# A change to a kernel

A Trainium2 kernel in Tile. Each change is traced through the code before it is run; then its result is given, and at the end why.

## The inputs

From the reference program:

~~~python
D_MODEL = 1024
BATCH = 1
SEQ = 512
DEPTH = 4
N_MIXERS = 3
RMS_EPS = 1e-6
LN_EPS = 1e-5
CONV_WIDTH = 3
SGU_CHUNK = 128
SGU_HALF = 2 * D_MODEL
SGU_GROUPS = 8
SGU_GROUP_DIM = SGU_HALF // SGU_GROUPS
RET_HEADS = 4
RET_QK_DIM = D_MODEL // RET_HEADS
RET_V_DIM = 2 * D_MODEL // RET_HEADS
RET_CHUNK = 128
ROPE_BASE = 10000.0
D_FF = -(-8 * D_MODEL // (3 * 256)) * 256
N_CONV = (DEPTH + 2) // 3
N_SGU = (DEPTH + 1) // 3
N_RET = DEPTH // 3
kernel_name = "hybrid_conv_sgu_retention_trunk"
_drawn_inputs = setup_inputs
def setup_inputs(seed: int = 0) -> dict:
    key = jax.random.key(seed)
    ks = jax.random.split(key, 20)
    f32 = jnp.float32
    nrm = lambda k, shape, scale: jax.random.normal(k, shape, f32) * scale
    D = D_MODEL
    return {
        "x": nrm(ks[0], (BATCH, SEQ, D), 1.0),
        "norm_mix_g": 1.0 + nrm(ks[1], (DEPTH, D), 0.01),
        "norm_ffn_g": 1.0 + nrm(ks[2], (DEPTH, D), 0.01),
        "final_norm_g": 1.0 + nrm(ks[3], (D,), 0.01),
        "conv_w_in": nrm(ks[4], (N_CONV, D, 3 * D), D ** -0.5),
        "conv_w": nrm(ks[5], (N_CONV, CONV_WIDTH, D), CONV_WIDTH ** -0.5),
        "conv_w_out": nrm(ks[6], (N_CONV, D, D), D ** -0.5),
        "sgu_w_in": nrm(ks[7], (N_SGU, D, 2 * SGU_HALF), D ** -0.5),
        "sgu_ln_g": 1.0 + nrm(ks[8], (N_SGU, SGU_HALF), 0.01),
        "sgu_ln_b": nrm(ks[9], (N_SGU, SGU_HALF), 0.01),
        "sgu_w_s": nrm(ks[10], (N_SGU, SGU_GROUPS, SGU_CHUNK, SGU_CHUNK), SGU_CHUNK ** -0.5),
        "sgu_b_s": 1.0 + nrm(ks[11], (N_SGU, SGU_GROUPS, SGU_CHUNK), 0.1),
        "sgu_w_out": nrm(ks[12], (N_SGU, SGU_HALF, D), SGU_HALF ** -0.5),
        "ret_w_in": nrm(ks[13], (N_RET, D, 6 * D), D ** -0.5),
        "ret_w_out": nrm(ks[14], (N_RET, 2 * D, D), (2 * D) ** -0.5),
        "ffn_w_gate": nrm(ks[15], (DEPTH, D, D_FF), D ** -0.5),
        "ffn_w_up": nrm(ks[16], (DEPTH, D, D_FF), D ** -0.5),
        "ffn_w_down": nrm(ks[17], (DEPTH, D_FF, D), D_FF ** -0.5),
    }
def setup_inputs(seed=0):
    import zlib
    import numpy as np
    out = dict(_drawn_inputs(seed))
    spreads = {}
    factors = {'norm_ffn_g': 4.336,
     'final_norm_g': 36.062,
     'sgu_ln_g': 64.0,
     'sgu_ln_b': 64.0,
     'sgu_b_s': 7.499}
    for name, (base, spread) in spreads.items():
        noise = np.random.default_rng([zlib.crc32(name.encode()), seed]).standard_normal(out[name].shape)
        drawn = base * np.exp(spread * noise) if base else spread * noise
        out[name] = __import__('jax').numpy.asarray(drawn.astype(out[name].dtype))
    for name, factor in factors.items():
        out[name] = (out[name] * factor).astype(out[name].dtype)
    return out
~~~

## The kernel

This version passes the check below.

~~~python
import math
from contextlib import ExitStack, contextmanager
from functools import partial
import numpy as np
import concourse.bacc as bacc
import concourse.bass as bass
import concourse.tile as tile
from concourse import mybir
from concourse.bass_utils import run_bass_kernel_spmd
F32 = mybir.dt.float32
F32R = mybir.dt.float32r
AF = mybir.ActivationFunctionType
ALU = mybir.AluOpType
PSUM = bass.MemoryType.PSUM
P = 128
D = 1024
T = 512
DEPTH = 4
NB = D // P
NT = T // P
FF = 2816
NF = FF // P
H = T // 2
FF_PARTS = ((0, 2), (2, 5), (5, 8), (8, 11))
SGU = 2048
GROUPS = 8
HEADS = 4
QK = 256
VD = 512
RMS_EPS = 1e-6
LN_EPS = 1e-5
AHEAD = 2
class Kernel:
    def __init__(self, ctx, tc, a):
        self.tc, self.nc, self.a = tc, tc.nc, a
        pool = lambda name, bufs, **kw: ctx.enter_context(tc.tile_pool(name=name, bufs=bufs, **kw))
        self.const = pool("const", 1)
        self.xp = pool("xp", 1)
        self.opp = pool("opp", 16)
        self.raw = pool("raw", 4)
        self.wp = pool("wp", 4)
        self.tmp = pool("tmp", 3)
        self.mcp = pool("mcp", 4)
        self.small = pool("small", 1)
        self.mm = pool("mm", 6, space=PSUM)
        self.aux = pool("aux", 2, space=PSUM)
        self.chunks, self.ready, self.next = [], {}, 0
        self.late = None
    @contextmanager
    def dense(self):
        with (
            self.tc.tile_pool(name="w7", bufs=4, reuse_waits="tile") as self.w7,
            self.tc.tile_pool(name="sums", bufs=2, reuse_waits="tile") as self.sums,
            self.tc.tile_pool(name="hid", bufs=6, reuse_waits="tile") as self.hid,
            self.tc.tile_pool(name="rp", bufs=1, reuse_waits="tile") as self.rp,
        ):
            yield
    @contextmanager
    def mixed(self):
        with self.tc.tile_pool(name="blk", bufs=30, reuse_waits="tile") as self.blk:
            yield
    def block(self, name, dt=F32):
        return self.blk.tile([P, T], dt, tag="blk", name=name)
    def pair(self, name, dt=F32R):
        return self.opp.tile([P, 2 * T], dt, tag="op", name=name)
    def temp(self, name, width=2 * T):
        return self.tmp.tile([P, width], F32, tag="tmp", name=name)
    def acc(self, name):
        return self.mm.tile([P, T], F32, tag="mm", name=name)
    def plan(self, src, nk, width):
        self.chunks.append((src, nk, width))
    def plan7(self, src):
        self.chunks.append((src, 0, 0))
    def prepare(self, i):
        nc = self.nc
        src, nk, width = self.chunks[i]
        if nk == 0:
            return self.prepare7(i)
        n = nk * width
        raw = self.raw.tile([P, n], F32, tag="raw", name=f"raw{i}")
        nc.sync.dma_start(raw, src)
        h = self.wp.tile([P, n], F32R, tag="h", name=f"wh{i}")
        nc.scalar.copy(h, raw)
        l = self.wp.tile([P, n], F32R, tag="l", name=f"wl{i}")
        nc.vector.tensor_sub(l, raw, h.bitcast(F32))
        return (h.rearrange("p (k m) -> p k m", k=nk), l.rearrange("p (k m) -> p k m", k=nk))
    def prepare7(self, i):
        nc = self.nc
        src = self.chunks[i][0]
        out = [[] for _ in range(8)]
        for half in range(2):
            raw = self.raw.tile([P, NB // 4, 4, P], F32, tag="raw", name=f"raw{i}{half}")
            nc.sync.dma_start(raw, src[half])
            sums = self.sums.tile([P, NB // 4, 4, P], F32, tag="sums", name=f"sums{i}{half}")
            a11, a12, a22, a21 = (raw[:, :, j] for j in range(4))
            s1, s2, s3, s4 = (sums[:, :, j] for j in range(4))
            nc.gpsimd.tensor_add(s1, a21, a22)
            nc.gpsimd.tensor_sub(s2, s1, a11)
            nc.gpsimd.tensor_sub(s4, a12, s2)
            nc.vector.tensor_sub(s3, a11, a21)
            for x, n, first, pool in ((raw, 3, 0, self.w7), (sums, 4, 3, self.wp)):
                h, l = (pool.tile([P, NB // 4, n, P], F32R, tag=part, name=f"w{part}{i}{half}{n}") for part in "hl")
                self.split(x[:, :, :n], h, l)
                for j in range(n):
                    out[first + j] += [(h[:, k, j], l[:, k, j]) for k in range(NB // 4)]
        return out
    def weights(self):
        i = self.next
        for j in range(i, min(i + AHEAD, len(self.chunks))):
            if j not in self.ready and (self.chunks[j][1] or self.chunks[i][1] == 0 or j == i):
                self.ready[j] = self.prepare(j)
        self.next += 1
        return self.ready.pop(i)
    def split(self, src, h, l):
        self.nc.scalar.copy(h, src)
        self.nc.vector.tensor_sub(l, src, h.bitcast(F32))
    def split_block(self, src, name):
        h, l = self.block(name + "h", F32R), self.block(name + "l", F32R)
        self.split(src, h, l)
        return h, l
    def product(self, ps, terms, first=True, last=True, more=False):
        nc = self.nc
        seq = []
        for lh, ll, rh, rl in terms[:-1]:
            seq += [(lh, rh), (lh, rl)]
        seq += [(ll, rh) for lh, ll, rh, rl in terms[:-1]]
        lh, ll, rh, rl = terms[-1]
        seq += [(lh, rh), (lh, rl), (ll, rh)]
        for i, (x, y) in enumerate(seq):
            nc.tensor.matmul(
                ps, x, y, start=first and i == 0, stop=last and i == len(seq) - 1, skip_group_check=more
            )
    def columns(self, name, acts):
        ps = self.acc(name)
        nk = 0
        while nk < len(acts):
            h, l = self.weights()
            n = h.shape[1]
            self.product(
                ps,
                [(h[:, k], l[:, k], acts[nk + k][0], acts[nk + k][1]) for k in range(n)],
                nk == 0,
                nk + n == len(acts),
            )
            nk += n
        return ps
    def columns7(self, name, then):
        nc = self.nc
        w = self.weights()
        c1, c5, c2 = (self.acc(name + n)[:, :H] for n in "152")
        m1, u2, u3, m5 = (self.mcp.tile([P, H], F32, tag="mc", name=name + "m") for i in range(4))
        xs, xt = self.xs, self.xt
        def part(ps, slot, op, at, first):
            at = slice(at * H, (at + 1) * H)
            self.product(
                ps,
                [(*w[slot][k], o[0][:, at], o[1][:, at]) for k, o in enumerate(op)],
                first,
                more=not first,
            )
        y = self.temp(name + "y")
        part(c1, 0, xs, 1, True)
        nc.scalar.copy(m1, c1)
        part(c5, 3, xt, 0, True)
        nc.scalar.copy(m5, c5)
        self.finish()
        part(c1, 4, xt, 1, False)
        nc.scalar.copy(u2, c1)
        part(c2, 1, xs, 3, True)
        nc.vector.tensor_add(y[:, H : 2 * H], c2, m1)
        part(c5, 6, xs, 2, False)
        nc.vector.tensor_add(y[:, :H], c5, u2)
        part(c1, 5, xt, 2, False)
        nc.scalar.copy(u3, c1)
        nc.vector.tensor_add(y[:, 2 * H : 3 * H], m5, u3)
        def end():
            part(c1, 2, xt, 3, False)
            then(y, c1)
        self.late = end
    def finish(self):
        end, self.late = self.late, None
        if end:
            end()
    def rows(self, name, acts):
        out = [self.acc(f"{name}{c}") for c in range(NT)]
        nk = 0
        while nk < len(acts):
            h, l = self.weights()
            n = h.shape[1]
            for c in range(NT):
                t = slice(c * P, (c + 1) * P)
                self.product(
                    out[c],
                    [(acts[nk + k][0][:, t], acts[nk + k][1][:, t], h[:, k], l[:, k]) for k in range(n)],
                    nk == 0,
                    nk + n == len(acts),
                )
            nk += n
        return out
    def squares(self, src):
        nc = self.nc
        sq = self.temp("sq")
        nc.scalar.activation(sq, src, AF.Square)
        if self.sum is None:
            self.sum = self.small.tile([P, T], F32, tag="sum", name="sum", bufs=1)
            nc.gpsimd.tensor_scalar_add(sq[:, T:], sq[:, T:], RMS_EPS * D / P)
            nc.gpsimd.tensor_add(self.sum, sq[:, :T], sq[:, T:])
        else:
            nc.gpsimd.tensor_add(self.sum, self.sum, sq[:, :T])
            nc.gpsimd.tensor_add(self.sum, self.sum, sq[:, T:])
    def rsqrt(self, ps, out, t):
        nc = self.nc
        nc.scalar.sqrt(out, ps)
        nc.vector.reciprocal(out, out)
        nc.vector.tensor_mul(t, out, out)
        nc.vector.scalar_tensor_tensor(t, t, -0.5, ps, ALU.mult, ALU.mult)
        nc.vector.scalar_tensor_tensor(out, t, 1.5, out, ALU.add, ALU.mult)
    def scale_of(self, total, mean, r, t, parts=1):
        ps = self.aux.tile([P, T], F32, tag="aux", name="scale")
        self.nc.tensor.matmul(ps, mean, total, start=True, stop=True)
        for i in range(parts):
            s = slice(i * T // parts, (i + 1) * T // parts)
            self.rsqrt(ps[:, s], r[:, s], t[:, s])
        return r
    def scale_twice(self):
        r = self.rp.tile([P, 2 * T], F32, tag="r", name="r")
        self.scale_of(self.sum, self.mean_d, r[:, :T], r[:, T:])
        self.nc.scalar.copy(r[:, T:], r[:, :T])
        return r
    def scale_of_tokens(self, total, name):
        nc = self.nc
        ps = self.aux.tile([P, NT], F32, tag="aux", name=name + "ps")
        for c in range(NT):
            nc.tensor.matmul(ps[:, c : c + 1], total[:, c * P : (c + 1) * P], self.mean_d[:, :1], start=True, stop=True)
        r = self.small.tile([P, NT], F32, tag="rtok", name=name)
        t = self.small.tile([P, NT], F32, tag="rt", name=name + "t")
        self.rsqrt(ps, r, t)
        return r
    def operand(self, k, g, seven):
        nc = self.nc
        x = self.x[k]
        h, l = self.pair(f"xh{k}"), self.pair(f"xl{k}")
        gm = lambda b: self.gain[:, g * NB + 2 * k + b : g * NB + 2 * k + b + 1]
        self.xs[k] = (h, l)
        if not seven:
            for b in range(2):
                s = slice(b * T, (b + 1) * T)
                nc.scalar.mul(h[:, s], x[:, s], gm(b))
                nc.vector.scalar_tensor_tensor(l[:, s], x[:, s], gm(b), h[:, s].bitcast(F32), ALU.mult, ALU.subtract)
            return
        xg, xt = self.temp("xg"), self.temp("xt")
        for b in range(2):
            nc.scalar.mul(xg[:, b * T : (b + 1) * T], x[:, b * T : (b + 1) * T], gm(b))
        q = lambda t, i: t[:, i * H : (i + 1) * H]
        b12, b11, b22, b21 = (q(xg, i) for i in range(4))
        t1, t2, t3, t4 = (q(xt, i) for i in range(4))
        nc.vector.tensor_sub(t1, b12, b11)
        nc.gpsimd.tensor_sub(t2, b22, t1)
        nc.vector.tensor_sub(t3, b22, b12)
        nc.gpsimd.tensor_sub(t4, b21, t2)
        self.split(xg, h, l)
        th, tl = self.pair(f"th{k}"), self.pair(f"tl{k}")
        self.split(xt, th, tl)
        self.xt[k] = (th, tl)
    def blocks(self):
        return [(h[:, s], l[:, s]) for h, l in self.xs for s in (slice(0, T), slice(T, 2 * T))]
    def leave(self, acts, g, seven=False, final=True):
        nc = self.nc
        if final:
            self.xs, self.xt, self.sum = [None] * (NB // 2), [None] * (NB // 2), None
        self.finish()
        for m in range(NB):
            ps = self.columns("out", acts)
            x = self.x[m // 2]
            s = slice(m % 2 * T, (m % 2 + 1) * T)
            nc.vector.tensor_add(x[:, s], ps, x[:, s])
            if final and m % 2:
                if g is not None:
                    self.operand(m // 2, g, seven)
                self.squares(x)
    def times(self, out, y, c, f):
        nc = self.nc
        n = 3 * H
        nc.vector.tensor_mul(out[:, :n], y[:, :n], f[:, :n])
        nc.vector.tensor_mul(out[:, n:], c, f[:, n:])
    def ffn(self, i, g, seven):
        nc = self.nc
        self.r = None
        for lo, hi in FF_PARTS:
            hid = []
            gate = []
            def gated(y, c):
                if self.r is None:
                    self.r = self.scale_twice()
                self.times(y, y, c, self.r)
                nc.scalar.activation(y, y, AF.Silu)
                nc.vector.tensor_mul(y, y, self.r)
                gate.append(y)
            def upped(y, c):
                self.times(y, y, c, gate.pop())
                h = self.hid.tile([P, 2 * T], F32R, tag="hid", name="hidh")
                l = self.hid.tile([P, 2 * T], F32R, tag="hid", name="hidl")
                self.split(y, h, l)
                hid.extend([(h[:, :T], l[:, :T]), (h[:, T:], l[:, T:])])
            for m in range(lo, hi):
                self.columns7("pg", gated)
                self.columns7("pu", upped)
            self.leave(hid, g, seven, hi == NF // 2)
    def conv(self, j, g, seven):
        nc = self.nc
        self.r = None
        cw = self.conv_w
        for half in range(2):
            acts, got = [], []
            def kept(y, c):
                got.append((y, c))
                if len(got) == 1 and self.r:
                    scaled()
            def scaled():
                (y, c) = got[0]
                self.times(y, y, c, self.r)
                nc.gpsimd.tensor_mul(y, y, self.r)
            def mixed(m, yb, cb):
                if self.r is None:
                    self.r = self.scale_twice()
                    scaled()
                r = self.r
                (yc, _), (yz, cz) = got
                got.clear()
                tap = lambda b, k: cw[:, (j * NB + 2 * m + b) * 3 + k : (j * NB + 2 * m + b) * 3 + k + 1]
                self.times(yc, yz, cz, yc)
                o = yz
                for b in range(2):
                    s = b * T
                    nc.scalar.mul(o[:, s : s + T], yc[:, s : s + T], tap(b, 2))
                    for k in (1, 0):
                        d = 2 - k
                        nc.vector.scalar_tensor_tensor(
                            o[:, s + d : s + T], yc[:, s : s + T - d], tap(b, k), o[:, s + d : s + T], ALU.mult, ALU.add
                        )
                nc.gpsimd.tensor_mul(o, o, r)
                self.times(yb, yb, cb, o)
                h = self.hid.tile([P, 2 * T], F32R, tag="hid", name="yh")
                l = self.hid.tile([P, 2 * T], F32R, tag="hid", name="yl")
                self.split(yb, h, l)
                acts.extend([(h[:, :T], l[:, :T]), (h[:, T:], l[:, T:])])
            for m in range(half * NB // 4, (half + 1) * NB // 4):
                self.columns7("pc", kept)
                self.columns7("pz", kept)
                self.columns7("pb", partial(mixed, m))
            self.leave(acts, g, seven, half == 1)
    def sgu(self, j, g, seven):
        nc, a = self.nc, self.a
        cg = SGU // T
        acts = self.blocks()
        v, rt = [], None
        stats = self.small.tile([P, NT, cg, 6], F32, tag="stats", name="stats")
        for q in range(cg):
            ps = self.rows("pv", acts)
            if rt is None:
                rt = self.scale_of_tokens(self.sum, "rt")
                r = self.scale_of(self.sum, self.mean_d, self.block("r"), self.temp("rs", T))
            v.append([])
            for c in range(NT):
                if c % 2 == 0:
                    two = self.pair("v", F32)
                t = two[:, c % 2 * T : (c % 2 + 1) * T]
                nc.scalar.activation(t, ps[c], AF.Gelu, scale=rt[:, c : c + 1])
                nc.vector.bn_stats(stats[:, c, q], t)
                v[q].append(t)
        mv = self.small.tile([P, NT, 2], F32, tag="mv", name="mv")
        for c in range(NT):
            nc.vector.bn_aggr(mv[:, c], stats[:, c])
        rstd = self.small.tile([P, NT], F32, tag="rstd", name="rstd")
        t = self.small.tile([P, NT], F32, tag="rt", name="rstdt")
        nc.vector.tensor_scalar(mv[:, :, 1], mv[:, :, 1], LN_EPS, None, ALU.add)
        self.rsqrt(mv[:, :, 1], rstd, t)
        for q in range(cg):
            gb = self.temp("gb")
            lg, lb = gb[:, :T], gb[:, T:]
            s = slice(q * T, (q + 1) * T)
            nc.sync.dma_start(lg, a["sgu_ln_g"][j, s].partition_broadcast(P))
            nc.sync.dma_start(lb, a["sgu_ln_b"][j, s].partition_broadcast(P))
            for c in range(NT):
                t = v[q][c]
                nc.vector.tensor_scalar(t, t, mv[:, c, 0:1], rstd[:, c : c + 1], ALU.subtract, ALU.mult)
                nc.gpsimd.tensor_mul(t, t, lg)
                nc.gpsimd.tensor_add(t, t, lb)
        ws, bs = [], []
        for k in range(2):
            w = self.block("ws")
            w4 = w.rearrange("p (g t) -> p g t", t=P)
            nc.sync.dma_start(w4, a["sgu_w_s"][j, :, 4 * k : 4 * k + 4, :])
            nc.gpsimd.affine_select(
                w4, w4, pattern=[[0, 4], [1, P]], compare_op=ALU.is_ge, fill=0.0, base=0, channel_multiplier=-1
            )
            ws.append(w)
            b = self.block("bs")
            nc.sync.dma_start(b, a["sgu_b_s"][j].rearrange("g t -> (g t)")[k * T : (k + 1) * T].partition_broadcast(P))
            bs.append(b)
        for half in range(2):
            us = []
            for m in range(half * NB, half * NB + NB):
                ps = self.columns("pu", acts)
                u = self.temp("u", T)
                nc.vector.tensor_mul(u, ps, r)
                nc.scalar.activation(u, u, AF.Gelu)
                grp = m * P // (SGU // GROUPS)
                at = slice((grp % 4) * P, (grp % 4 + 1) * P)
                col = slice((m % 4) * P, (m % 4 + 1) * P)
                ps = self.acc("ps")
                for c in range(NT):
                    nc.tensor.matmul(
                        ps[:, c * P : (c + 1) * P], v[m // 4][c][:, col], ws[grp // 4][:, at], start=True, stop=True
                    )
                s = self.temp("s", T)
                nc.vector.tensor_add(
                    s.rearrange("p (c t) -> p c t", c=NT),
                    ps.rearrange("p (c t) -> p c t", c=NT),
                    bs[grp // 4][:, at].unsqueeze(1).broadcast_to([P, NT, P]),
                )
                nc.vector.tensor_mul(s, s, u)
                us.append(self.split_block(s, "us"))
            self.leave(us, g, seven, half == 1)
    def retention(self, j, g, seven):
        nc, a = self.nc, self.a
        acts = self.blocks()
        cs = self.pair("cs", F32)
        cos, sin = cs[:, :T], cs[:, T:]
        rr = self.pair("rr", F32)
        nc.sync.dma_start(cos, a["cos"])
        nc.sync.dma_start(sin, a["sin"])
        mean_v = self.block("mean_v")[:, :P]
        nc.gpsimd.memset(mean_v, 1.0 / VD)
        r = rt = None
        y = None
        for hd in range(HEADS):
            rot = []
            for which in ("q", "k"):
                p1 = self.columns(which + "1", acts)
                if r is None:
                    r = self.scale_of(self.sum, self.mean_d, rr[:, :T], rr[:, T:])
                    rt = self.scale_of_tokens(self.sum, "rt")
                    nc.vector.tensor_mul(cos, cos, r)
                    nc.vector.tensor_mul(sin, sin, r)
                p2 = self.columns(which + "2", acts)
                t13, t24 = self.pair("t13", F32), self.temp("t24")
                t1, t3, t2, t4 = t13[:, :T], t13[:, T:], t24[:, :T], t24[:, T:]
                nc.vector.tensor_mul(t1, p1, cos)
                nc.vector.tensor_mul(t2, p2, sin)
                nc.vector.tensor_sub(t1, t1, t2)
                nc.vector.tensor_mul(t3, p2, cos)
                nc.vector.tensor_mul(t4, p1, sin)
                nc.vector.tensor_add(t3, t3, t4)
                h, l = self.pair(which + "h"), self.pair(which + "l")
                self.split(t13, h, l)
                rot.append([(t13[:, s], h[:, s], l[:, s]) for s in (slice(0, T), slice(T, 2 * T))])
            q, k = rot
            pv = self.rows("pv", acts)
            v = []
            for c in range(NT):
                t = self.block("v") if c == NT - 1 else self.temp("v", T)
                nc.scalar.mul(t, pv[c], rt[:, c : c + 1])
                v.append(t if c == NT - 1 else self.split_block(t, "v"))
            dec = self.block("dec")
            nc.sync.dma_start(dec, a["decay"][hd])
            sc = []
            for c in range(NT):
                n = T - c * P
                ps = self.acc("ps")
                key, qry = slice(c * P, (c + 1) * P), slice(c * P, T)
                if c < NT - 1:
                    self.product(
                        ps[:, :n],
                        [(k[b][1][:, key], k[b][2][:, key], q[b][1][:, qry], q[b][2][:, qry]) for b in range(2)],
                    )
                    t = self.temp("s", T)
                else:
                    for b in range(2):
                        nc.tensor.matmul(ps[:, :n], k[b][0][:, key], q[b][0][:, qry], start=b == 0, stop=b == 1)
                    t = self.block("s")
                nc.vector.tensor_mul(t[:, :n], ps[:, :n], dec[:, :n])
                if c < NT - 1:
                    h, l = self.block("sh", F32R), self.block("sl", F32R)
                    nc.scalar.copy(h[:, :n], t[:, :n])
                    nc.vector.tensor_sub(l[:, :n], t[:, :n], h[:, :n].bitcast(F32))
                    sc.append((h, l))
                else:
                    sc.append(t)
            gate = []
            for e in range(VD // P):
                gate.append(self.gate(acts, r))
                if e < VD // P - 2:
                    continue
                for f in range(3) if e == VD // P - 2 else [3]:
                    ps = self.acc("po")
                    col = slice(f * P, (f + 1) * P)
                    for c in range(NT - 1):
                        n = T - c * P
                        self.product(
                            ps[:, c * P :],
                            [(v[c][0][:, col], v[c][1][:, col], sc[c][0][:, :n], sc[c][1][:, :n])],
                            c == 0,
                            False,
                        )
                    nc.tensor.matmul(ps[:, T - P :], v[-1][:, col], sc[-1][:, :P], start=False, stop=True)
                    if f == 0:
                        osum = self.block("osum")
                        nc.scalar.activation(osum, ps, AF.Square)
                        nc.gpsimd.tensor_scalar_add(osum, osum, RMS_EPS * VD / P)
                    else:
                        sq = self.temp("osq", T)
                        nc.scalar.activation(sq, ps, AF.Square)
                        nc.gpsimd.tensor_add(osum, osum, sq)
                    nc.vector.tensor_mul(gate[f], ps, gate[f])
            if y:
                self.leave(y, g, seven, False)
            y = []
            ro = self.scale_of(osum, mean_v, rr[:, T:], self.temp("rs", T))
            for e in range(VD // P):
                nc.vector.tensor_mul(gate[e], gate[e], ro)
                y.append(self.split_block(gate[e], "y"))
        self.leave(y, g, seven)
    def gate(self, acts, r):
        ps = self.columns("pg", acts)
        t = self.block("gate")
        self.nc.vector.tensor_mul(t, ps, r)
        self.nc.scalar.activation(t, t, AF.Silu)
        return t
    def run(self):
        nc, a = self.nc, self.a
        for i in range(DEPTH):
            j, kind = divmod(i, 3)
            if kind == 0:
                for half in range(2):
                    for m in range(half * NB // 4, (half + 1) * NB // 4):
                        for part in (1, 2, 0):
                            self.plan7(a["conv_w_in"][j, part * NB // 2 + m])
                    for m in range(NB):
                        self.plan(a["conv_w_out"][j, m, half], NB // 2, P)
            elif kind == 1:
                for q in range(4):
                    for c in range(4):
                        self.plan(a["sgu_w_v"][j, q, c], 2, T)
                for half in range(2):
                    for m in range(half * NB, half * NB + NB):
                        self.plan(a["sgu_w_u"][j, m], NB, P)
                    for m in range(NB):
                        self.plan(a["sgu_w_out"][j, m, half], NB, P)
            else:
                for hd in range(HEADS):
                    for base in (0, NB):
                        for b in range(2):
                            self.plan(a["ret_w_qk"][j, base + 2 * hd + b], NB, P)
                    for c in range(4):
                        self.plan(a["ret_w_v"][j, hd, c], 2, T)
                    for e in range(4):
                        self.plan(a["ret_w_g"][j, 4 * hd + e], NB, P)
                    if hd:
                        for m in range(NB):
                            self.plan(a["ret_w_out"][j, m, hd - 1], VD // P, P)
                for m in range(NB):
                    self.plan(a["ret_w_out"][j, m, HEADS - 1], VD // P, P)
            for lo, hi in FF_PARTS:
                for m in range(lo, hi):
                    self.plan7(a["ffn_w_gate"][i, m])
                    self.plan7(a["ffn_w_up"][i, m])
                for m in range(NB):
                    self.plan(a["ffn_w_down"][i, m][:, 2 * lo * P : 2 * hi * P], 2 * (hi - lo), P)
        half = NB // 2
        self.x = [self.xp.tile([P, 2 * T], F32, name=f"x{k}") for k in range(half)]
        self.xs, self.xt, self.sum = [None] * half, [None] * half, None
        self.gain = self.const.tile([P, (2 * DEPTH + 1) * NB], F32, name="gain")
        self.conv_w = self.const.tile([P, 2 * NB * 3], F32, name="conv_w")
        for k in range(half):
            nc.scalar.dma_start(
                self.x[k].rearrange("p (b t) -> p b t", b=2),
                a["x"][2 * k * P : 2 * (k + 1) * P, :].rearrange("(b p) t -> p b t", b=2),
            )
            if k == 0:
                nc.scalar.dma_start(self.gain, a["gain"])
        nc.scalar.dma_start(self.conv_w, a["conv_w"])
        self.mean_d = self.const.tile([P, P], F32, name="mean_d")
        nc.gpsimd.memset(self.mean_d, 1.0 / D)
        for k in range(half):
            self.operand(k, 0, True)
        for k in range(half):
            self.squares(self.x[k])
        with self.dense():
            self.conv(0, 1, True)
            self.ffn(0, 2, False)
        with self.mixed():
            self.sgu(0, 3, True)
        with self.dense():
            self.ffn(1, 4, False)
        with self.mixed():
            self.retention(0, 5, True)
        with self.dense():
            self.ffn(2, 6, True)
            self.conv(1, 7, True)
            self.ffn(3, None, False)
        two = self.temp("r")
        r = self.scale_of(self.sum, self.mean_d, two[:, :T], two[:, T:], 2)
        for m in range(NB):
            gm = self.gain[:, 2 * DEPTH * NB + m : 2 * DEPTH * NB + m + 1]
            o = self.temp("fin", T)
            x = self.x[m // 2][:, m % 2 * T : (m % 2 + 1) * T]
            nc.vector.scalar_tensor_tensor(o, x, gm, r, ALU.mult, ALU.mult)
            nc.sync.dma_start(a["out"][m * P : (m + 1) * P, :], o)
def columns_by_two(w):
    n, k, m = w.shape
    w = w.reshape(n, 2, k // (4 * P), 2, P, m // (2 * P), 2, P).transpose(0, 5, 1, 4, 2, 6, 3, 7)
    return np.ascontiguousarray(w.reshape(n, m // (2 * P), 2, P, k // (4 * P), 4, P)[..., [0, 1, 3, 2], :])
def columns_first(w, parts=1):
    n, k, m = w.shape
    w = w.reshape(n, parts, k // P // parts, P, m // P, P).transpose(0, 4, 1, 3, 2, 5)
    w = w.reshape(n, m // P, parts, P, k // parts)
    return np.ascontiguousarray(w[:, :, 0] if parts == 1 else w)
def rows_first(w):
    n, k, m = w.shape
    w = w.reshape(n, k // (2 * P), 2, P, m // T, T).transpose(0, 4, 1, 3, 2, 5)
    return np.ascontiguousarray(w.reshape(n, m // T, k // (2 * P), P, 2 * T))
def tables():
    f = np.float32
    half = QK // 2
    inv = (f(10000.0) ** (-(np.arange(half, dtype=f) / f(half)))).astype(f)
    ang = np.arange(T, dtype=f)[None, :] * inv[:, None]
    lg = np.log(1.0 - 2.0 ** (-5.0 - np.arange(HEADS, dtype=np.float64)))
    diff = np.arange(T)[None, :] - np.arange(P)[:, None]
    dec = np.where(diff[None] >= 0, np.exp(np.maximum(diff, 0)[None] * lg[:, None, None]), 0.0) * QK**-0.5
    return np.cos(ang).astype(f), np.sin(ang).astype(f), dec.astype(f)
def by_partition(v):
    v = np.asarray(v)
    return np.ascontiguousarray(v.reshape(-1, P).T)
def kernel(**inputs):
    i = {k: np.asarray(v) for k, v in inputs.items()}
    cos, sin, dec = tables()
    gain = np.concatenate(
        [np.stack([i["norm_mix_g"], i["norm_ffn_g"]], 1).reshape(2 * DEPTH, D), i["final_norm_g"][None]]
    )
    cw = i["conv_w"].transpose(0, 2, 1).reshape(2, NB, P, 3).transpose(2, 0, 1, 3).reshape(P, -1)
    ret = i["ret_w_in"]
    arrays = {
        "x": np.ascontiguousarray(i["x"][0].T),
        "gain": by_partition(gain),
        "conv_w": np.ascontiguousarray(cw),
        "conv_w_in": columns_by_two(i["conv_w_in"]),
        "conv_w_out": columns_first(i["conv_w_out"], 2),
        "sgu_w_u": columns_first(i["sgu_w_in"][:, :, :SGU]),
        "sgu_w_v": rows_first(i["sgu_w_in"][:, :, SGU:]),
        "sgu_ln_g": i["sgu_ln_g"],
        "sgu_ln_b": i["sgu_ln_b"],
        "sgu_w_s": np.ascontiguousarray(i["sgu_w_s"].transpose(0, 3, 1, 2)),
        "sgu_b_s": i["sgu_b_s"],
        "sgu_w_out": columns_first(i["sgu_w_out"], 2),
        "ret_w_qk": columns_first(ret[:, :, : 2 * D]),
        "ret_w_v": rows_first(ret[:, :, 2 * D : 4 * D]),
        "ret_w_g": columns_first(ret[:, :, 4 * D :]),
        "ret_w_out": columns_first(i["ret_w_out"], 4),
        "ffn_w_gate": columns_by_two(i["ffn_w_gate"]),
        "ffn_w_up": columns_by_two(i["ffn_w_up"]),
        "ffn_w_down": columns_first(i["ffn_w_down"]),
        "cos": cos,
        "sin": sin,
        "decay": dec,
    }
    nc = bacc.Bacc("TRN2", target_bir_lowering=False, num_devices=1)
    aps, feed = {}, {}
    for name, v in arrays.items():
        feed[f"in_{name}"] = v
        aps[name] = nc.dram_tensor(f"in_{name}", v.shape, mybir.dt.from_np(v.dtype), kind="ExternalInput").ap()
    aps["out"] = nc.dram_tensor("out", (D, T), F32, kind="ExternalOutput").ap()
    with tile.TileContext(nc) as tc, ExitStack() as ctx:
        Kernel(ctx, tc, aps).run()
    res = run_bass_kernel_spmd(nc, [feed], core_ids=[0])
    return np.ascontiguousarray(np.asarray(res.results[0]["out"]).T)[None]
~~~

## The check

Each version is built for the chip and then run in the instruction-level simulator with its race detector on. The run must end, and the outputs must be finite and agree with the reference within bounds. A version can fail by a data race, a semaphore race, a deadlock, NaN or inf, wrong values, a read of memory that it has not written, or a refusal by the build. The simulator fills memory that was never written with NaN and refuses most reads of bytes that still belong to an earlier tile. Tile gives a tile its slot at its first write; tiles of one tag take their slots in the order in which the code first writes them, while other ready work may be reordered; a deadlock over slots is found when the kernel is built. The race detector takes semaphore waits and drains, with what follows from them, as order. Queue order serves between TensorE's matmuls and transposes, except in the row-tile case below; on another engine it does not order a compute instruction's write after an earlier compute instruction's read, whatever the distance. It also counts as data races, when nothing orders them, two engines on one PSUM bank and 32-partition quadrant, reads included; two matmuls from different row tiles of one tiling mode into one bank and quadrant; and two Pool instructions in which different Q7 cores both read or both write the same 16 partitions, the cores being counted from each operand's start partition. A wait on an engine's compute instruction covers its earlier compute instructions. Most reads of SBUF or PSUM bytes last written under another tensor's name are refused, padding included.

## Change 1, to the kernel above

~~~diff
--- before.py
+++ after.py
@@ -43,7 +43,8 @@
         self.mcp = pool("mcp", 4)
         self.small = pool("small", 1)
         self.mm = pool("mm", 6, space=PSUM)
-        self.aux = pool("aux", 2, space=PSUM)
+        self.aux = pool("aux", 1, space=PSUM)
+        self.rps = pool("rps", 1, space=PSUM)
         self.chunks, self.ready, self.next = [], {}, 0
         self.late = None
     @contextmanager
@@ -52,12 +53,11 @@
             self.tc.tile_pool(name="w7", bufs=4, reuse_waits="tile") as self.w7,
             self.tc.tile_pool(name="sums", bufs=2, reuse_waits="tile") as self.sums,
             self.tc.tile_pool(name="hid", bufs=6, reuse_waits="tile") as self.hid,
-            self.tc.tile_pool(name="rp", bufs=1, reuse_waits="tile") as self.rp,
         ):
             yield
     @contextmanager
     def mixed(self):
-        with self.tc.tile_pool(name="blk", bufs=30, reuse_waits="tile") as self.blk:
+        with self.tc.tile_pool(name="blk", bufs=29, reuse_waits="tile") as self.blk:
             yield
     def block(self, name, dt=F32):
         return self.blk.tile([P, T], dt, tag="blk", name=name)
@@ -148,7 +148,7 @@
         nc = self.nc
         w = self.weights()
         c1, c5, c2 = (self.acc(name + n)[:, :H] for n in "152")
-        m1, u2, u3, m5 = (self.mcp.tile([P, H], F32, tag="mc", name=name + "m") for i in range(4))
+        m1, u2, m5 = (self.mcp.tile([P, H], F32, tag="mc", name=name + "m") for i in range(3))
         xs, xt = self.xs, self.xt
         def part(ps, slot, op, at, first):
             at = slice(at * H, (at + 1) * H)
@@ -171,8 +171,7 @@
         part(c5, 6, xs, 2, False)
         nc.vector.tensor_add(y[:, :H], c5, u2)
         part(c1, 5, xt, 2, False)
-        nc.scalar.copy(u3, c1)
-        nc.vector.tensor_add(y[:, 2 * H : 3 * H], m5, u3)
+        nc.vector.tensor_add(y[:, 2 * H : 3 * H], c1, m5)
         def end():
             part(c1, 2, xt, 3, False)
             then(y, c1)
@@ -222,11 +221,14 @@
             s = slice(i * T // parts, (i + 1) * T // parts)
             self.rsqrt(ps[:, s], r[:, s], t[:, s])
         return r
-    def scale_twice(self):
-        r = self.rp.tile([P, 2 * T], F32, tag="r", name="r")
-        self.scale_of(self.sum, self.mean_d, r[:, :T], r[:, T:])
-        self.nc.scalar.copy(r[:, T:], r[:, :T])
-        return r
+    def scale_in_psum(self):
+        t = self.hid.tile([P, 2 * T], F32, tag="hid", name="rs")
+        r = self.scale_of(self.sum, self.mean_d, t[:, :T], t[:, T:])
+        ps = self.rps.tile([P, T], F32, tag="r", name="rps")
+        self.nc.scalar.copy(ps, r)
+        r2 = self.small.tile([P, H], F32, tag="r2", name="r2")
+        self.nc.vector.tensor_copy(r2, r[:, H:])
+        return ps, r2
     def scale_of_tokens(self, total, name):
         nc = self.nc
         ps = self.aux.tile([P, NT], F32, tag="aux", name=name + "ps")
@@ -283,6 +285,15 @@
         n = 3 * H
         nc.vector.tensor_mul(out[:, :n], y[:, :n], f[:, :n])
         nc.vector.tensor_mul(out[:, n:], c, f[:, n:])
+    def normed(self, y, c):
+        nc = self.nc
+        r, r2 = self.r
+        nc.vector.tensor_mul(y[:, :T], y[:, :T], r)
+        nc.vector.tensor_mul(y[:, T : T + H], y[:, T : T + H], r[:, :H])
+        nc.vector.tensor_mul(y[:, T + H :], c, r2)
+    def normed_again(self, y):
+        y = y.rearrange("p (b t) -> p b t", b=2)
+        self.nc.vector.tensor_mul(y, y, self.r[0].unsqueeze(1).broadcast_to([P, 2, T]))
     def ffn(self, i, g, seven):
         nc = self.nc
         self.r = None
@@ -291,10 +302,10 @@
             gate = []
             def gated(y, c):
                 if self.r is None:
-                    self.r = self.scale_twice()
-                self.times(y, y, c, self.r)
+                    self.r = self.scale_in_psum()
+                self.normed(y, c)
                 nc.scalar.activation(y, y, AF.Silu)
-                nc.vector.tensor_mul(y, y, self.r)
+                self.normed_again(y)
                 gate.append(y)
             def upped(y, c):
                 self.times(y, y, c, gate.pop())
@@ -318,13 +329,12 @@
                     scaled()
             def scaled():
                 (y, c) = got[0]
-                self.times(y, y, c, self.r)
-                nc.gpsimd.tensor_mul(y, y, self.r)
+                self.normed(y, c)
+                self.normed_again(y)
             def mixed(m, yb, cb):
                 if self.r is None:
-                    self.r = self.scale_twice()
+                    self.r = self.scale_in_psum()
                     scaled()
-                r = self.r
                 (yc, _), (yz, cz) = got
                 got.clear()
                 tap = lambda b, k: cw[:, (j * NB + 2 * m + b) * 3 + k : (j * NB + 2 * m + b) * 3 + k + 1]
@@ -338,7 +348,7 @@
                         nc.vector.scalar_tensor_tensor(
                             o[:, s + d : s + T], yc[:, s : s + T - d], tap(b, k), o[:, s + d : s + T], ALU.mult, ALU.add
                         )
-                nc.gpsimd.tensor_mul(o, o, r)
+                self.normed_again(o)
                 self.times(yb, yb, cb, o)
                 h = self.hid.tile([P, 2 * T], F32R, tag="hid", name="yh")
                 l = self.hid.tile([P, 2 * T], F32R, tag="hid", name="yl")
~~~

### Trace

1. The diff, hunk by hunk.
- Hunk 1: PSUM pool `aux` goes from 2 slots to 1; new PSUM pool `rps` with 1 slot.
- Hunk 2: SBUF pool `rp` is removed from `dense`; `blk` goes from 30 slots to 29.
- Hunk 3: tag `mc` has three tiles per `columns7` call; `u3` is gone.
- Hunk 4: `y[:, 2H:3H]` is formed on VectorE from `c1` (PSUM) and `m5` (SBUF).
- Hunk 5: `scale_in_psum` takes a `hid` tile `rs`, copies the scale into PSUM tile `rps` and its second half into SBUF tile `r2` (pool `small`, [128, 256]).
- Hunk 6: `normed` and `normed_again`, all VectorE.
- Hunks 7 to 9: `ffn` and `conv` call them; two GpSimd multiplies move to VectorE.

2. PSUM space. `mm` 6 + `aux` 1 + `rps` 1 = 8 tiles of [128, 512] fp32, 2 KiB each. The Trainium skill, page "PSUM — Partial Sum Buffer", gives 8 banks of 2 KiB per partition; the count fits exactly, as 6 + 2 did.

3. SBUF space, KiB per partition. Lasting pools: `xp` 16, `opp` 64, `raw` 16, `wp` 32, `tmp` 12, `mcp` 4, `const` about 1, `small` about 2.6, so about 147.6 before. `r2` adds 1 for the whole kernel. Dense: `rp` frees 4, net −3. Mixed: `blk` 60 becomes 58, net −1. Both phases shrink.

4. Operand legality. The same page says a VectorE instruction takes at most one tensor input from PSUM and that engine writes to PSUM need a 4-byte dtype.
- `tensor_add(y[:, 2 * H : 3 * H], c1, m5)`: only `c1` is PSUM.
- `normed`: the first two lines pair SBUF `y` with PSUM `r`; the third pairs PSUM `c` with SBUF `r2`.
- `normed_again`: SBUF `y` with a broadcast of `rps`, a read with step 0 along the free dimension.
- `scalar.copy(ps, r)` writes fp32. GpSimd no longer touches the scale.
All are legal.

5. Values. `normed` scales `y[0:512]` by `r[0:512]`, `y[512:768]` by `r[0:256]`, and writes `y[768:1024] = c * r[256:512]`: the old `times` with `[r, r]`. `c1 + m5` equals `m5 + u3`. The next matmul into `c1`, in `end()`, now follows a VectorE read rather than a ScalarE read; Tile tracks both. `rps` is written in full before any read, and `r2` reads `rs[:, 256:512]`, which `rsqrt` wrote.

6. `hid` slots (6). Does `rs` crowd out the three (h, l) pairs of a part? `rs` is first written in the first `gated`, or the first `mixed`, before any `hid` tile of that part; the earlier pairs were consumed by `leave`. Its last readers are the two copies straight after. In `ffn` the first part (0, 2) has 4 tiles plus `rs` = 5; in `conv` half 0 also 4 + 1. No wait arises.

7. `aux` at 1 slot, `rps` and `r2` at 1 slot. Each `aux` tile is read only by its own `rsqrt`. In `sgu`, `rtps` is released after its `rsqrt`, which needs only `self.sum`; `scale` then takes the bank. Its `rsqrt` writes `block("r")` and `temp("rs")`, both free. A new `rps` is written after the prior layer's last `normed_again`, which precedes that layer's `leave`. These close.

8. `blk` at 29 in `sgu`. Held throughout: `r` 1, `ws` 2, `bs` 2. Half 0 adds 8 × 2 `us` tiles: 21. Half 1's tiles are written after `leave` of half 0 is issued; the first 8 take free slots and the rest wait on `leave` matmuls that stand earlier and need no `blk` slot. No cycle.

9. `blk` in `retention`, head 0. `mean_v` 1; `v` 3 × 2 + 1 = 7; `dec` 1; scores 3 × 2 + 1 = 7: total 16. `dec` is released after the fourth score multiply: 15. Four gates and `osum`: 20. After `po` for f = 3 the 14 `v` and score tiles go; `osum` goes after `scale_of`; each gate goes after its split. Carried to head 1: `mean_v` + 8 `y` = 9.

10. Head 1 (heads 2 and 3 are alike). The old `y` is read only by `self.leave(y, g, seven, False)`, which stands after the gate loop. Running count:
- `v`: 9 + 7 = 16; `dec`: 17.
- scores c = 0, 1, 2: 19, 21, 23; `s` at c = 3: 24, written by the multiply that is the last reader of `dec`; then 23.
- gates e = 0, 1, 2: 24, 25, 26.
- at e = 2, `osum` (f = 0): 27. The `v` and score tiles stay, since f = 3 reads them.
- gate e = 3: 28. `po` for f = 3 then frees 14.
The peak is 28, not 30. Recount against the old constant: 1 + 8 + 7 + 7 + 4 + 1 = 28, and 29 if `dec` were still counted. So the old 30 had slack, and 29 holds even the larger figure. Can early writes take the spare slot? First writes of tag `blk` follow code order, so the next head's `dec` DMA cannot claim a slot before the new `y` tiles, which come after the 14 are freed. No deadlock over `blk`.

11. `mm` slots (6), with the reader of `c1` moved. In `conv`, m = 0: `pc` takes three banks, of which `c5`, `c2` are released and `c1` is held until `scaled()` in `mixed`. `pz` takes three; its `c1` is held until `mixed`. `pb` takes three: 5 live. `mixed(0)` runs in `finish()` of the next `pc`, whose `c1` (6th) and `c5` (7th) are written before it; `pb`'s `c5` and `c2` are released by adds already issued, so the live set is 3 `c1` + 2 = 5. The diff leaves these lifetimes as they were.

12. `mc` at 4 slots. Three tiles per call, `m1`, `m5`, `u2`, all read within the same call. The next call's `m1` has a spare slot; `m5` waits on a VectorE add issued earlier.

13. Bank conflicts on `rps`. ScalarE writes it once; afterwards only VectorE reads it, and those reads wait on the write. A later ScalarE write follows the release of the earlier tile, which depends on all its readers. On `c1`, ScalarE reads (`m1`, `u2`) and the new VectorE read are separated by matmuls into the same bank, each ordered by Tile's tracking within the tile. No matmul targets `rps`, so its written-bits play no part.

14. VectorE neighbours. `normed_again(o)` follows the `scalar_tensor_tensor` chain on `o` and precedes `times(yb, yb, cb, o)`; `normed` followed by `normed_again` rewrites `y` in place. These are dependencies on tracked tiles, for which Tile emits the waits. The removed GpSimd multiplies carried no wait that another instruction relied on alone.

15. Weighing. No fault was found in space, operands, values or slots. The riskiest change is `bufs=29` on `blk`; it is closed by the count of 28 live tiles at `gate.append(self.gate(acts, r))` for e = 3. The riskiest new access is the read of `c` in `normed`, closed by `tensor_mul(y[:, T + H :], c, r2)` taking the SBUF copy. The version is expected to pass.

Verdict before the run: it passes the check (chance of passing: 82 in 100).

### Result

The version passed the check.

## Why change 1 passed

A near version deadlocked:

~~~text
DeadlockException: Deadlock detected!
Tile rs_666 (needed by I-669, InstActivation from kernel.py::212) is waiting for a slot of tag 'tmp' of pool 'tmp' (bufs=3); all of that tag's slots are held by pby_500, pcy_258, pzy_373.
Tile wh503_756 (needed by I-758, InstTensorCopy from kernel.py::115) is waiting for a slot of tag 'h' of pool 'w7' (bufs=4); all of that tag's slots are held by wh303_471, wh313_486, wh403_598, wh413_613.
Tile raw8_1031 (needed by I-1032, InstDMACopy from kernel.py::81) is waiting for a slot of tag 'raw' of pool 'raw' (bufs=4); all of that tag's slots are held by raw50_749, raw51_764, raw6_880, raw7_1011.
[cut]
~~~

From that version to this one:

~~~diff
--- before.py
+++ after.py
@@ -96,7 +96,7 @@
             s1, s2, s3, s4 = (sums[:, :, j] for j in range(4))
             nc.gpsimd.tensor_add(s1, a21, a22)
-            nc.vector.tensor_sub(s2, s1, a11)
-            nc.vector.tensor_sub(s4, a12, s2)
-            nc.gpsimd.tensor_sub(s3, a11, a21)
+            nc.gpsimd.tensor_sub(s2, s1, a11)
+            nc.gpsimd.tensor_sub(s4, a12, s2)
+            nc.vector.tensor_sub(s3, a11, a21)
             for x, n, first, pool in ((raw, 3, 0, self.w7), (sums, 4, 3, self.wp)):
                 h, l = (pool.tile([P, NB // 4, n, P], F32R, tag=part, name=f"w{part}{i}{half}{n}") for part in "hl")
@@ -223,5 +223,5 @@
         return r
     def scale_in_psum(self):
-        t = self.temp("rs")
+        t = self.hid.tile([P, 2 * T], F32, tag="hid", name="rs")
         r = self.scale_of(self.sum, self.mean_d, t[:, :T], t[:, T:])
         ps = self.rps.tile([P, T], F32, tag="r", name="rps")
~~~

The weakest place was the new scratch tile in `scale_in_psum`. In `conv` the scale is first formed inside the first `mixed` call, and at that moment all three `tmp` slots are held by the `y` tiles of `pc`, `pz` and `pb`. The near version took `t = self.temp("rs")`. Its message names exactly this: `rs_666` waits for tag `tmp` (bufs=3), held by `pby_500`, `pcy_258`, `pzy_373`. Those three are released only after `scaled()` and the rest of `mixed`, which need `self.r`, which needs `rs`. The rule comes from the code and the message: a tile cannot get a slot of a tag whose holders all wait on that tile. The other waits in the message, on `w7` and `raw`, likely queue behind this one. The build gave no program, so nothing reached a chip.

The line that keeps it right is `t = self.hid.tile([P, 2 * T], F32, tag="hid", name="rs")`. No `yh` or `yl` tile is written yet at that point, and half 0 needs at most 4 + 1 of 6 slots. In the kernel before the change, the separate pool `rp` gave the same protection. The other hunk of the diff swaps the engines of three subtractions in `prepare7` and takes or frees no `tmp` tile.

The other risks close in the code: `blk` peaks at 28 of 29, and `tensor_mul(y[:, T + H :], c, r2)` keeps one PSUM input per VectorE instruction.

The trace in hindsight. Step 6 decided it: `rs` is written "before any `hid` tile of that part", with 4 + 1 = 5 of 6 slots in use, which recounts correctly. Step 8 is false in one count: `ws[0]` and `bs[0]` are not held throughout, since `grp // 4` is 0 only for m < 8. They are last read at m = 7, so half 0 ends with 3 + 16 = 19 live tiles, not 21, and 10 slots are free, not 8. The error overcounts, and the conclusion of no cycle stands. Step 7 is loose for `conv`: the last `normed_again` is issued inside `leave`, by `self.finish()`, ahead of the matmuls of its `columns` loop. The count of 28 live `blk` tiles in step 10 also recounts: 1 + 8 + 7 + 7 + 4 + 1. Step 15 ranked `bufs=29` as the riskiest change and did not name the pool of `rs`, which the near version's deadlock shows to be the sharper place; the trace never counted the three `tmp` slots held at the first `mixed`. The pass settles, for the build and the simulator, that the step-0 PSUM read in `normed_again` is accepted; on a chip it is not run.

To carry over. When a change adds a scratch tile inside a deferred callback, list the tiles of that tag that are live at its first write and check that the holders of a full set do not all wait on the scratch tile's result.
